# A change to a kernel

A Trainium2 kernel in Tile. Each change is traced through the code before it is run; then its result is given, and at the end why.

## The inputs

From the reference program:

~~~python
D_MODEL = 1024
BATCH = 1
SEQ = 512
DEPTH = 2
HEAD_DIM = 64
A_HEADS = 4
DILATED_PATTERNS = ((128, 1), (512, 4), (2048, 16))
WIN_BLOCK = 64
B_HEADS = 8
MLA_Q_LORA = 384
MLA_KV_LORA = 256
MLA_NOPE = 64
MLA_ROPE = 32
MLA_V = 64
ROPE_THETA = 10000.0
C_HEADS = 4
DIFF_QK = 32
DIFF_V = 64
D_FF = 2816
QUERY_BLOCK = 128
EPS = 1e-6
NEG_INF = -1e30
A_COLS = 3 * A_HEADS * HEAD_DIM
B_COLS = MLA_Q_LORA + MLA_KV_LORA + MLA_ROPE
C_COLS = 2 * (C_HEADS * 2 * DIFF_QK) + C_HEADS * DIFF_V
N_IN = A_COLS + B_COLS + C_COLS
D_MIX = A_HEADS * HEAD_DIM + B_HEADS * MLA_V + C_HEADS * DIFF_V
kernel_name = "hybrid_dilated_mla_diff_macaron_encoder"
_drawn_inputs = setup_inputs
def setup_inputs(seed: int = 0) -> dict:
    key = jax.random.key(seed)
    ks = iter(jax.random.split(key, 32))
    f32 = jnp.float32
    def dense(shape, fan_in):
        return jax.random.normal(next(ks), shape, f32) * (fan_in ** -0.5)
    def gain(shape):
        return 1.0 + 0.02 * jax.random.normal(next(ks), shape, f32)
    return {
        "x": jax.random.normal(next(ks), (BATCH, SEQ, D_MODEL), f32),
        "positions": jnp.broadcast_to(jnp.arange(SEQ, dtype=jnp.int32), (BATCH, SEQ)),
        "ffn1_norm": gain((DEPTH, D_MODEL)),
        "ffn1_w_gate": dense((DEPTH, D_MODEL, D_FF), D_MODEL),
        "ffn1_w_up": dense((DEPTH, D_MODEL, D_FF), D_MODEL),
        "ffn1_w_down": dense((DEPTH, D_FF, D_MODEL), D_FF),
        "mix_norm": gain((DEPTH, D_MODEL)),
        "w_in": dense((DEPTH, D_MODEL, N_IN), D_MODEL),
        "mla_q_norm": gain((DEPTH, MLA_Q_LORA)),
        "mla_w_uq": dense((DEPTH, MLA_Q_LORA, B_HEADS * (MLA_NOPE + MLA_ROPE)), MLA_Q_LORA),
        "mla_kv_norm": gain((DEPTH, MLA_KV_LORA)),
        "mla_w_ukv": dense((DEPTH, MLA_KV_LORA, B_HEADS * (MLA_NOPE + MLA_V)), MLA_KV_LORA),
        "diff_lambda_q1": 0.1 * jax.random.normal(next(ks), (DEPTH, DIFF_QK), f32),
        "diff_lambda_k1": 0.1 * jax.random.normal(next(ks), (DEPTH, DIFF_QK), f32),
        "diff_lambda_q2": 0.1 * jax.random.normal(next(ks), (DEPTH, DIFF_QK), f32),
        "diff_lambda_k2": 0.1 * jax.random.normal(next(ks), (DEPTH, DIFF_QK), f32),
        "diff_head_norm": gain((DEPTH, DIFF_V)),
        "w_out": dense((DEPTH, D_MIX, D_MODEL), D_MIX),
        "ffn2_norm": gain((DEPTH, D_MODEL)),
        "ffn2_w_gate": dense((DEPTH, D_MODEL, D_FF), D_MODEL),
        "ffn2_w_up": dense((DEPTH, D_MODEL, D_FF), D_MODEL),
        "ffn2_w_down": dense((DEPTH, D_FF, D_MODEL), D_FF),
        "final_norm": gain((D_MODEL,)),
    }
def setup_inputs(seed=0):
    import zlib
    import numpy as np
    out = dict(_drawn_inputs(seed))
    spreads = {}
    factors = {'ffn1_norm': 4.17,
     'mix_norm': 2.944,
     'mla_q_norm': 8.0,
     'mla_kv_norm': 8.0,
     'diff_lambda_k2': 4.032,
     'diff_head_norm': 5.375,
     'ffn2_norm': 5.408,
     'final_norm': 2.741}
    for name, (base, spread) in spreads.items():
        noise = np.random.default_rng([zlib.crc32(name.encode()), seed]).standard_normal(out[name].shape)
        drawn = base * np.exp(spread * noise) if base else spread * noise
        out[name] = __import__('jax').numpy.asarray(drawn.astype(out[name].dtype))
    for name, factor in factors.items():
        out[name] = (out[name] * factor).astype(out[name].dtype)
    return out
~~~

## The kernel

This version passes the check below.

~~~python
import math
from contextlib import ExitStack
from functools import partial
import numpy as np
import concourse.bass as bass
import concourse.tile as tile
from concourse import mybir
F32 = mybir.dt.float32
F32R = mybir.dt.float32r
I32 = mybir.dt.int32
AF = mybir.ActivationFunctionType
ALU = mybir.AluOpType
AX = mybir.AxisListType
P = 128
D = 1024
S = 512
DEPTH = 2
DFF = 2816
KD = D // P
QC = S // P
NJ = DFF // P
HJ = NJ // 2
EPS = 1e-6
A_SLOPE = [2.0 ** -(2 * i + 1) for i in range(4)]
C_SLOPE = [2.0 ** -(2 * i + 2) for i in range(4)]
BIG = 3.0e38
G_F1, G_MIX, G_F2, G_FIN, G_Q, G_KV, G_DH = 0, 16, 32, 48, 56, 62, 66
NG = 68
C_ID, C_BONES, C_ONES, C_INV, C_SGN, C_CSC, C_ASC = 0, 128, 256, 384, 385, 386, 388
NCONST = 390
def slowly(steps, n):
    for _ in steps:
        for _ in range(n):
            yield
def finish(steps):
    while True:
        try:
            next(steps)
        except StopIteration as e:
            return e.value
class Kern:
    def __init__(self, ctx, tc, io, out):
        self.tc = tc
        self.nc = tc.nc
        self.io = io
        self.out = out
        pool = lambda name, bufs, **kw: ctx.enter_context(tc.tile_pool(name=name, bufs=bufs, **kw))
        self.keep = pool("keep", 1)
        self.slots = pool("slots", 52)
        self.big = pool("big", 7)
        self.wraw = pool("wraw", 3)
        self.whi = pool("whi", 3)
        self.wlo = pool("wlo", 3)
        self.small = pool("small", 12)
        self.dram = pool("dram", 1, space=bass.MemoryType.DRAM)
        self.psum = pool("psum", 8, space=bass.MemoryType.PSUM)
        self.n = 0
        self.nd, self.ba = [], [[] for _ in range(4)]
        self.running = []
    def name(self, s):
        self.n += 1
        return f"{s}_{self.n}"
    def slot(self, s, dt=F32, parts=P):
        return self.slots.tile([parts, S], dt, tag="s", name=self.name(s))
    def pair(self, s):
        return self.slot(s + "h", F32R), self.slot(s + "l", F32R)
    def bigt(self, s, shape, dt=F32):
        return self.big.tile(shape, dt, tag="b", name=self.name(s))
    def ps(self, s):
        return self.psum.tile([P, S], F32, tag="ps", name=self.name(s))
    def col(self, s, n=1):
        return self.small.tile([P, n], F32, tag=f"c{n}", name=self.name(s))
    def start(self, steps):
        self.running.append(steps)
    def tick(self):
        for g in list(self.running):
            if next(g, 1):
                self.running.remove(g)
    def ticking(self, steps):
        for _ in steps:
            self.tick()
    def settle(self):
        while self.running:
            self.tick()
    def stream(self, blocks):
        self.blocks = blocks
        self.loaded = {}
        self.halves = {}
        self.nload = self.nsplit = self.nget = 0
        self.advance()
    def advance(self, ahead=1):
        nc = self.nc
        while self.nload < len(self.blocks) and self.nload < self.nget + 3:
            src = self.blocks[self.nload]
            t = self.wraw.tile(list(src.shape), F32, tag="w", name=self.name("wr"))
            nc.sync.dma_start(t, src)
            self.loaded[self.nload] = t
            self.nload += 1
        while self.nsplit < self.nload and self.nsplit < self.nget + 1 + ahead:
            t = self.loaded.pop(self.nsplit)
            hi = self.whi.tile(list(t.shape), F32R, tag="w", name=self.name("wh"))
            lo = self.wlo.tile(list(t.shape), F32R, tag="w", name=self.name("wl"))
            nc.scalar.copy(hi, t)
            nc.vector.tensor_tensor(lo, t, hi.bitcast(F32), ALU.subtract)
            self.halves[self.nsplit] = (hi, lo)
            self.nsplit += 1
    def weight(self, ahead=1):
        self.advance(ahead)
        w = self.halves.pop(self.nget)
        self.nget += 1
        return w
    def mm3(self, ps, a, b, first, last):
        mm = self.nc.tensor.matmul
        mm(ps, a[0], b[0], start=first, stop=False)
        mm(ps, a[0], b[1], start=False, stop=False)
        mm(ps, a[1], b[0], start=False, stop=last)
    class Norm:
        pass
    def norm_chunk(self, nm, src, gain, last):
        nc = self.nc
        if gain is not None:
            hi, lo = self.pair("xg")
            nc.scalar.activation(hi, src, AF.Copy, scale=gain)
        sq = self.slot("sq")
        nc.scalar.activation(sq, src, AF.Square)
        yield
        if gain is not None:
            nc.vector.scalar_tensor_tensor(lo, src, gain, hi.bitcast(F32), ALU.mult, ALU.subtract)
            nm.xg.append((hi, lo))
        if nm.acc is None:
            nm.acc = sq
        else:
            nc.gpsimd.tensor_tensor(nm.acc, nm.acc, sq, ALU.add)
        if last:
            yield
            if gain is None or nm.scale:
                nc.scalar.preload_act_table_set("natural_log_exp_and_others")
            r = yield from self.rstd_steps(nm.acc, self.ones, nm.dim)
            if nm.scale:
                nm.rs = self.slot("rs")
                nc.vector.tensor_scalar(nm.rs, r, nm.scale, None, ALU.mult)
            nm.r = r
    def new_norm(self, dim=D, scale=None):
        nm = Kern.Norm()
        nm.xg, nm.acc, nm.r, nm.rc, nm.dim, nm.scale = [], None, None, None, dim, scale
        return nm
    def rstd_steps(self, acc, ones, dim):
        nc = self.nc
        hi, lo = self.pair("ss")
        nc.scalar.copy(hi, acc)
        yield
        nc.vector.tensor_tensor(lo, acc, hi.bitcast(F32), ALU.subtract)
        yield
        ps = self.ps("ssq")
        nc.tensor.matmul(ps, ones, hi, start=True, stop=False)
        nc.tensor.matmul(ps, ones, lo, start=False, stop=True)
        yield
        v = self.slot("var")
        nc.vector.tensor_scalar(v, ps, 1.0 / dim, EPS, ALU.mult, ALU.add)
        yield
        y = self.slot("y")
        nc.scalar.activation(y, v, AF.Ln)
        nc.scalar.activation(y, y, AF.Exp, scale=-0.5)
        yield
        t = self.slot("nt")
        nc.vector.tensor_tensor(t, y, y, ALU.mult)
        nc.vector.tensor_tensor(t, t, v, ALU.mult)
        nc.vector.tensor_scalar(t, t, -0.5, 1.5, ALU.mult, ALU.add)
        r = self.slot("r")
        nc.vector.tensor_tensor(r, t, y, ALU.mult)
        return r
    def rstd(self, acc, ones, dim):
        return finish(self.rstd_steps(acc, ones, dim))
    def split_steps(self, src, s, scale=None, eng=None):
        hi, lo = self.pair(s)
        nc = self.nc
        if scale is None:
            nc.scalar.copy(hi, src)
            yield
            (eng or nc.vector).tensor_tensor(lo, src, hi.bitcast(F32), ALU.subtract)
        else:
            nc.scalar.activation(hi, src, AF.Copy, scale=scale)
            yield
            nc.vector.scalar_tensor_tensor(lo, src, scale, hi.bitcast(F32), ALU.mult, ALU.subtract)
        return hi, lo
    def rcol_steps(self, nm):
        nc = self.nc
        while nm.r is None:
            yield
        ps = self.ps("rc")
        for t in range(QC):
            nc.tensor.transpose(ps[:, t * P:(t + 1) * P], nm.r[:, t * P:(t + 1) * P], self.ident)
        yield
        c = self.col("rcol", 4)
        nc.vector.tensor_copy(c, ps.rearrange("p (t c) -> p t c", t=QC)[:, :, 0])
        nm.rc = c
    def setup(self):
        nc, io, keep = self.nc, self.io, self.keep
        self.x = []
        self.gains = keep.tile([P, NG], F32, name="gains")
        nc.scalar.dma_start(self.gains, io["gains"])
        for k in range(KD):
            t = self.slot("x")
            nc.scalar.dma_start(t, io["xT"][:, k, :])
            self.x.append(t)
        cst = keep.tile([P, NCONST], F32, name="cst")
        nc.scalar.dma_start(cst, io["consts"])
        self.ident = cst[:, C_ID:C_ID + P]
        self.cst = cst
        rep = keep.tile([P, 256], F32R, name="rep")
        nc.vector.tensor_copy(rep, cst[:, C_BONES:C_BONES + 256])
        self.bones = rep[:, 0:P]
        self.ones = rep[:, P:2 * P]
    def setup_angles(self):
        nc, io, keep = self.nc, self.io, self.keep
        cst = self.cst
        self.posr = keep.tile([P, S], I32, name="posr")
        nc.sync.dma_start(self.posr, io["pos"].partition_broadcast(P))
        self.posc = keep.tile([P, QC], I32, name="posc")
        nc.sync.dma_start(self.posc, io["posc"])
        ang = self.slot("ang")
        nc.vector.tensor_copy(ang, self.posr)
        nc.vector.tensor_scalar(ang, ang, cst[:, C_INV:C_INV + 1], None, ALU.mult)
        kk = self.slot("kk")
        magic = 1.5 * 2.0 ** 23
        nc.vector.tensor_scalar(kk, ang, 1.0 / (2 * math.pi), magic, ALU.mult, ALU.add)
        nc.vector.tensor_scalar(kk, kk, magic, None, ALU.subtract)
        c1 = 6.28125
        c2 = float(np.float32(np.floor((2 * math.pi - c1) * 2.0 ** 21) / 2.0 ** 21))
        c3 = 2 * math.pi - c1 - c2
        for c in (c1, c2, c3):
            nc.vector.scalar_tensor_tensor(ang, kk, -c, ang, ALU.mult, ALU.add)
        lim = 3.1415925
        nc.vector.tensor_scalar(ang, ang, lim, -lim, ALU.min, ALU.max)
        self.sinT = keep.tile([P, S], F32, name="sinT")
        self.cosT = keep.tile([P, S], F32, name="cosT")
        nc.scalar.activation(self.sinT, ang, AF.Sin)
        nc.vector.tensor_scalar(self.sinT, self.sinT, cst[:, C_SGN:C_SGN + 1], None, ALU.mult)
        nc.scalar.activation(kk, ang, AF.Sin, scale=0.5)
        nc.vector.tensor_tensor(kk, kk, kk, ALU.mult)
        nc.vector.tensor_scalar(self.cosT, kk, -2.0, 1.0, ALU.mult, ALU.add)
    def setup_bias(self, q):
        nc = self.nc
        d, f, nd = self.slot("di", I32), self.slot("df"), self.slot("nd")
        nc.gpsimd.tensor_tensor(d, self.posr, self.posc[:, q:q + 1].broadcast_to([P, S]), ALU.subtract)
        yield
        nc.vector.tensor_copy(f, d)
        nc.vector.scalar_tensor_tensor(nd, f, -1.0, f, ALU.mult, ALU.min)
        yield
        t = self.dram.tile([P, S], F32, name=f"nd{q}")
        nc.gpsimd.dma_start(t, nd)
        self.nd.append(t)
        for h in range(4):
            b = self.slot("bi")
            nc.gpsimd.dma_start(b, self.io["lncm"][h, :, q, :])
            yield
            nc.gpsimd.tensor_tensor(b, b, nd, ALU.add)
            t = self.dram.tile([P, S], F32, name=f"ba{h}_{q}")
            nc.gpsimd.dma_start(t, b)
            self.ba[h].append(t)
    def setup_all(self):
        self.setup_angles()
        for q in range(QC):
            yield
            yield from self.setup_bias(q)
    def ffn_blocks(self, l, f):
        out = []
        for h in range(2):
            for j in range(HJ):
                for g in range(2):
                    out.append(self.io["wgu"][l, f, h * HJ + j, :, g])
            for m in range(KD):
                out.append(self.io["wdn"][l, f, h, m, :, 0:6])
                out.append(self.io["wdn"][l, f, h, m, :, 6:11])
        return out
    def product(self, ps, w, rhs, ks, first, last, i0=0):
        for k in ks:
            self.mm3(ps, (w[0][:, k - i0, :], w[1][:, k - i0, :]), rhs[k], k == first, k == last)
            if k % 2:
                self.tick()
    def gate_steps(self, nm, pss, hi, lo):
        nc = self.nc
        while nm.r is None:
            yield
        t = self.slot("t1")
        nc.vector.tensor_tensor(t, pss[0], nm.r, ALU.mult)
        yield
        nc.scalar.activation(t, t, AF.Silu)
        yield
        nc.vector.tensor_tensor(t, pss[1], t, ALU.mult)
        yield
        nc.scalar.copy(hi, t)
        yield
        nc.vector.tensor_tensor(lo, t, hi.bitcast(F32), ALU.subtract)
    def down_steps(self, nm, m, ps, after):
        nc = self.nc
        t = self.slot("dt")
        nc.vector.tensor_tensor(t, ps, nm.rs, ALU.mult)
        nc.vector.tensor_tensor(self.x[m], self.x[m], t, ALU.add)
        yield
        if after:
            yield from after(m)
    def ffn(self, nm, after, task=None):
        for half in range(2):
            hh = [self.bigt("hh", [P, 4, S], F32R) for _ in range(3)]
            hl = [self.bigt("hl", [P, 4, S], F32R) for _ in range(3)]
            h = [(hh[k // 4][:, k % 4, :], hl[k // 4][:, k % 4, :]) for k in range(HJ)]
            for j in range(HJ):
                if j == 1 and task and half == 0:
                    self.start(slowly(task, 6))
                w = [self.weight()]
                pss = [self.ps("gu"), self.ps("gu")]
                self.product(pss[0], w[0], nm.xg, range(KD - 1), 0, KD - 1)
                w.append(self.weight())
                self.product(pss[1], w[1], nm.xg, range(KD - 1), 0, KD - 1)
                for g in range(2):
                    self.product(pss[g], w[g], nm.xg, [KD - 1], 0, KD - 1)
                self.start(self.gate_steps(nm, pss, *h[j]))
            if half == 1:
                nm.xg = None
            for m in range(KD):
                ps = self.ps("dn")
                for c in range(2):
                    w = self.weight()
                    self.product(ps, w, h, range(6 * c, 6 + 5 * c), 0, HJ - 1, 6 * c)
                self.start(self.down_steps(nm, m, ps, after if half == 1 else None))
    def scores(self, q, k, rows, qc):
        ps = self.ps("sc")
        c = slice(qc * P, (qc + 1) * P)
        self.mm3(ps, (q[0][rows, c], q[1][rows, c]), (k[0][rows, :], k[1][rows, :]), True, True)
        return ps
    def biased_max(self, ps, bias, scale):
        p, nm = self.slot("p"), self.col("nm")
        self.nc.vector.tensor_tensor_reduce(p, ps, bias, -scale, BIG, ALU.add, ALU.min, accum_out=nm)
        return p, p, nm, -1.0
    def plain_max(self, ps):
        nm = self.col("nm")
        self.nc.vector.tensor_reduce(nm, ps, AX.X, ALU.max, negate=True)
        return None, ps, nm, 1.0
    def exp(self, e):
        p, src, nm, scale = e
        if p is None:
            p = self.slot("p")
        s = self.col("s")
        self.nc.scalar.activation(p, src, AF.Exp, bias=nm, scale=scale, accum_out=s)
        return p, s
    def new_pt(self):
        return (self.bigt("pth", [P, QC, S], F32R), self.bigt("ptl", [P, QC, S], F32R))
    def turn(self, u, pt):
        nc = self.nc
        ps = self.ps("tr")
        for k in range(QC):
            c = slice(k * P, (k + 1) * P)
            nc.tensor.transpose(ps[:, c], u["p"][:, c], self.ident)
        c = slice(u["qc"] * P, (u["qc"] + 1) * P)
        u["t"] = (pt[0][:, :, c], pt[1][:, :, c], ps.rearrange("p (k c) -> p k c", k=QC))
    def turned_hi(self, u):
        hi, lo, src = u["t"]
        self.nc.scalar.copy(hi, src)
    def turned_lo(self, u):
        hi, lo, src = u["t"]
        self.nc.vector.tensor_tensor(lo, src, hi.bitcast(F32), ALU.subtract)
    def weigh(self, v, par, pt, o, odd, light):
        nc = self.nc
        ps = self.ps("av")
        c = slice(odd * P, (odd + 1) * P)
        for k in range(QC):
            nc.tensor.matmul(ps, v[:, par, k, c], pt[0][:, k, :], start=(k == 0), stop=False)
            nc.tensor.matmul(ps, v[:, par, k, c], pt[1][:, k, :], start=False, stop=(k == QC - 1))
        yield
        mine, other = (slice(64, 128), slice(0, 64)) if odd else (slice(0, 64), slice(64, 128))
        if light:
            t = self.slot("ot")
            nc.scalar.copy(t[mine, :], ps[other, :])
            nc.scalar.copy(o[mine, :], ps[mine, :])
            yield
            nc.gpsimd.tensor_tensor(o[mine, :], t[mine, :], o[mine, :], ALU.add)
        else:
            nc.scalar.copy(o[mine, :], ps[other, :])
            yield
            nc.vector.tensor_tensor(o[mine, :], ps[mine, :], o[mine, :], ALU.add)
        yield
    def put_v(self, v, kc, ps, rc):
        nc = self.nc
        src = ps.rearrange("p (a e c) -> p a e c", e=2, c=64)
        dst = v[:, :, kc, :].rearrange("p a (f c) -> p a f c", f=4)
        hi = dst[:, :, 0:4:3, :]
        lo = dst[:, :, 1:3, :]
        nc.scalar.activation(hi, src, AF.Copy, scale=rc)
        yield
        for e in range(2):
            nc.vector.scalar_tensor_tensor(lo[:, :, e, :], src[:, :, e, :], rc, hi[:, :, e, :].bitcast(F32),
                                           ALU.mult, ALU.subtract)
    def mix_blocks(self, l):
        io = self.io
        out = [io["wf"][l, t] for t in range(9, 13)]
        out += [io["wv"][l, :, 2 * i:2 * i + 2] for i in range(4)]
        out += [io["wf"][l, t] for t in range(4, 9)]
        out += [io["wkpe"][l]]
        out += [io["wf"][l, t] for t in range(4)]
        out += [io["wuq"][l, :, 4:6], io["wkvv"][l], io["wkvn"][l], io["wuq"][l, :, 0:2], io["wuq"][l, :, 2:4]]
        out += [io["wo"][l, m] for m in range(KD)]
        return out
    def project(self, nm, act, cols=P):
        w = self.weight()
        ps = self.ps("pj")
        for k in range(KD):
            self.mm3(ps[0:cols], (w[0][:, k, :], w[1][:, k, :]), nm.xg[k], k == 0, k == KD - 1)
            if k % 2:
                yield
        self.start(self.projected(nm, ps, act, cols))
    def projected(self, nm, ps, act, n):
        while nm.r is None:
            yield
        t = self.slot("pt")
        self.nc.vector.tensor_tensor(t[0:n], ps[0:n], nm.r[0:n], ALU.mult)
        yield
        yield from act(t)
    def rope_steps(self, t, n, s):
        nc = self.nc
        sh = self.slot("rsh")
        nc.vector.stream_shuffle(sh[0:n], t[0:n], list(range(16, 32)) + list(range(16)))
        yield
        nc.gpsimd.tensor_tensor(sh[0:n], sh[0:n], self.sinT[0:n], ALU.mult)
        nc.gpsimd.tensor_tensor(t[0:n], t[0:n], self.cosT[0:n], ALU.mult)
        nc.gpsimd.tensor_tensor(t[0:n], t[0:n], sh[0:n], ALU.add)
        yield
        hi, lo = self.pair(s)
        nc.scalar.copy(hi[0:n], t[0:n])
        yield
        nc.vector.tensor_tensor(lo[0:n], t[0:n], hi[0:n].bitcast(F32), ALU.subtract)
        return hi, lo
    def lam_steps(self, l, res):
        nc = self.nc
        lam_init = 0.8 - 0.6 * math.exp(-0.3 * l)
        lv = self.slot("lv")
        nc.sync.dma_start(lv[:, 0:128], self.io["lams"][l:l + 1, :].partition_broadcast(P))
        yield
        yield
        e = self.col("le", 2)
        lam = self.col("lam", 2)
        junk = self.slot("junk")
        for i in range(2):
            nc.vector.tensor_tensor_reduce(junk[:, 0:32], lv[:, 64 * i:64 * i + 32], lv[:, 64 * i + 32:64 * i + 64],
                                           1.0, 0.0, ALU.mult, ALU.add, accum_out=e[:, i:i + 1])
        yield
        nc.scalar.activation(e, e, AF.Exp)
        yield
        nc.vector.tensor_tensor(lam[:, 0:1], e[:, 1:2], e[:, 0:1], ALU.subtract)
        nc.vector.tensor_scalar(lam[:, 0:1], lam[:, 0:1], lam_init, None, ALU.subtract)
        nc.vector.tensor_scalar(lam[:, 1:2], self.gains[:, G_DH + l:G_DH + l + 1], 1.0 - lam_init, None, ALU.mult)
        res["nlam"], res["gdh"] = lam[:, 0:1], lam[:, 1:2]
    def mix(self, l, nm, after):
        nc, io = self.nc, self.io
        g = self.gains
        bt = {}
        ab, cb = {}, {}
        def keep_split(d, key, scale=None):
            def act(t):
                d[key] = yield from self.split_steps(t, key[0], scale)
            return act
        nq, nkv = self.new_norm(384, 96 ** -0.5), self.new_norm(256)
        def keep_norm(n, base, t, last):
            return lambda x: self.norm_chunk(n, x, g[:, base + t:base + t + 1], last)
        def keep_rope(t):
            bt["krot"] = yield from self.rope_steps(t, 32, "krot")
        self.start(self.rcol_steps(nm))
        for t in range(2):
            self.ticking(self.project(nm, keep_split(cb, ("q", t), self.cst[:, C_CSC + t:C_CSC + t + 1])))
        self.start(self.lam_steps(l, bt))
        for t in range(2):
            self.ticking(self.project(nm, keep_split(cb, ("k", t))))
        va = self.bigt("va", [P, 2, QC, 256], F32R)
        vc = self.bigt("vc", [P, 2, QC, 256], F32R)
        pv = [self.ps("pv") for _ in range(QC)]
        for i in range(4):
            w = self.weight()
            for t in range(QC):
                c = slice(t * P, (t + 1) * P)
                for kk in range(2):
                    k = 2 * i + kk
                    self.mm3(pv[t], (nm.xg[k][0][:, c], nm.xg[k][1][:, c]), (w[0][:, kk, :], w[1][:, kk, :]),
                             k == 0, k == KD - 1)
                if i == 3:
                    self.start(self.put_v(va, t, pv[t][:, 0:256], nm.rc[:, t:t + 1]))
                    self.start(self.put_v(vc, t, pv[t][:, 256:512], nm.rc[:, t:t + 1]))
                self.tick()
        def fill():
            for t in range(3):
                yield from self.project(nm, keep_norm(nq, G_Q + 3 * l, t, t == 2))
            for t in range(2):
                yield from self.project(nm, keep_norm(nkv, G_KV + 2 * l, t, t == 1))
            self.start(self.rcol_steps(nkv))
            yield from self.project(nm, keep_rope, 32)
            for t in range(2):
                yield from self.project(nm, keep_split(ab, ("q", t), self.cst[:, C_ASC + t:C_ASC + t + 1]))
            for t in range(2):
                yield from self.project(nm, keep_split(ab, ("k", t)))
            nm.xg = nm.acc = None
        filler = [fill()]
        mixed = {}
        outs = {}
        def middle(u):
            rs = []
            for p, s in u["e"]:
                ri = self.col("ri")
                nc.vector.reciprocal(ri, s)
                rs.append(ri)
            p = u["p"] = u["e"][0][0]
            if len(rs) == 2:
                nc.vector.tensor_tensor(rs[1], rs[1], bt["nlam"], ALU.mult)
            for (q, s), ri in zip(u["e"], rs):
                nc.gpsimd.tensor_scalar(q, q, ri, 1.0, ALU.mult, ALU.mult)
            if len(rs) == 2:
                nc.gpsimd.tensor_tensor(p, p, u["e"][1][0], ALU.add)
        def head_a(h):
            pr, odd = divmod(h, 2)
            rows = slice(64 * odd, 64 * odd + 64)
            st = {}
            def load(u):
                u["b"] = self.slot("bias")
                nc.sync.dma_start(u["b"], self.ba[h][u["qc"]])
            def front(u):
                u["e"] = [self.biased_max(self.scores(ab["q", pr], ab["k", pr], rows, u["qc"]), u["b"], A_SLOPE[h])]
            def post():
                if not odd:
                    outs["a", pr] = self.slot("oa")
                o = outs["a", pr]
                yield from self.weigh(va, pr, st["pt"], o, odd, True)
                if odd:
                    mixed[pr] = yield from self.split_steps(o, "ma", eng=nc.gpsimd)
            return st, load, front, post
        def head_c(h):
            pr, odd = divmod(h, 2)
            st = {}
            def load(u):
                u["b"] = self.slot("bias")
                nc.sync.dma_start(u["b"], self.nd[u["qc"]])
            def front(u):
                u["e"] = []
                for c in range(2):
                    rows = slice(64 * odd + 32 * c, 64 * odd + 32 * c + 32)
                    u["e"].append(self.biased_max(self.scores(cb["q", pr], cb["k", pr], rows, u["qc"]), u["b"], C_SLOPE[h]))
            def post():
                if not odd:
                    outs["c", pr] = self.slot("oc")
                o = outs["c", pr]
                yield from self.weigh(vc, pr, st["pt"], o, odd, False)
                if odd:
                    sq = self.slot("sq")
                    nc.scalar.activation(sq, o, AF.Square)
                    r = yield from self.rstd_steps(sq, self.bones, 64)
                    nc.vector.scalar_tensor_tensor(o, o, bt["gdh"], r, ALU.mult, ALU.mult)
                    yield
                    mixed[6 + pr] = yield from self.split_steps(o, "mc")
            return st, load, front, post
        def prep_v(t):
            w = bt["wv"]
            c = slice(t * P, (t + 1) * P)
            ps = self.ps("pv")
            for k in range(2):
                self.mm3(ps, (nkv.xg[k][0][:, c], nkv.xg[k][1][:, c]), (w[0][:, k, :], w[1][:, k, :]), k == 0, k == 1)
            yield
            for i in range(2):
                yield from self.put_v(bt["vb"][i], t, ps[:, 256 * i:256 * i + 256], nkv.rc[:, t:t + 1])
        def prep_rope(t):
            w = bt["wr"]
            ps = self.ps("qr")
            for k in range(3):
                self.mm3(ps, (w[0][:, t, k, :], w[1][:, t, k, :]), nq.xg[k], k == 0, k == 2)
            yield
            qt = self.slot("qt")
            nc.vector.tensor_tensor(qt, ps, nq.rs, ALU.mult)
            bt["qrot"].append((yield from self.rope_steps(qt, P, "qrot")))
        def prep_pair(pr):
            wk, wq, qrot, krot = bt["wk"], bt["wq", pr // 2], bt["qrot"], bt["krot"]
            ps = self.ps("qn")
            for k in range(3):
                self.mm3(ps, (wq[0][:, pr % 2, k, :], wq[1][:, pr % 2, k, :]), nq.xg[k], k == 0, k == 2)
            yield
            qe = self.slot("qe")
            nc.vector.tensor_tensor(qe, ps, nq.rs, ALU.mult)
            ps = self.ps("kn")
            for k in range(2):
                self.mm3(ps, (wk[0][:, pr, k, :], wk[1][:, pr, k, :]), nkv.xg[k], k == 0, k == 1)
            yield
            ke = self.slot("ke")
            nc.vector.tensor_tensor(ke, ps, nkv.r, ALU.mult)
            qe = yield from self.split_steps(qe, "qe", eng=nc.gpsimd)
            ke = yield from self.split_steps(ke, "ke", eng=nc.gpsimd)
            qo, ko = self.pair("qo"), self.pair("ko")
            for i in range(2):
                b = 64 * (pr % 2)
                for dst, src in ((qo[i][0:64], qe[i][64:128]), (ko[i][0:64], ke[i][64:128]),
                                 (qe[i][64:96], qrot[pr // 2][i][b:b + 32]),
                                 (qo[i][64:96], qrot[pr // 2][i][b + 32:b + 64]),
                                 (ke[i][64:96], krot[i][0:32]), (ko[i][64:96], krot[i][0:32])):
                    nc.sync.dma_start(dst.bitcast(F32), src.bitcast(F32))
            bt["qk", 2 * pr], bt["qk", 2 * pr + 1] = (qe, ke), (qo, ko)
        def head_b(h):
            pr, odd = divmod(h, 2)
            st = {}
            def front(u):
                q, k = bt["qk", h]
                u["e"] = [self.plain_max(self.scores(q, k, slice(0, 96), u["qc"]))]
            def post():
                if not odd:
                    outs["b", pr] = self.slot("ob")
                o = outs["b", pr]
                yield from self.weigh(bt["vb"][pr // 2], pr % 2, st["pt"], o, odd, True)
                if odd:
                    mixed[2 + pr] = yield from self.split_steps(o, "mb", eng=nc.gpsimd)
            return st, None, front, post
        units = []
        for hd in [head_c(h) for h in range(4)] + [head_a(h) for h in range(4)] + [head_b(h) for h in range(8)]:
            for qc in range(QC):
                units.append({"qc": qc, "head": hd})
        def prep_chain():
            while filler:
                yield
            bt["wr"] = self.weight(0)
            yield
            yield
            bt["wv"] = self.weight(0)
            bt["qrot"] = []
            for t in range(2):
                self.start(prep_rope(t))
                yield
            bt["vb"] = [self.bigt("vb", [P, 2, QC, 256], F32R) for _ in range(2)]
            for t in range(QC):
                self.start(prep_v(t))
                yield
            bt["wk"] = self.weight(0)
            yield
            for pr in range(4):
                if pr % 2 == 0:
                    bt["wq", pr // 2] = self.weight(0)
                    yield
                    yield
                while bt["i"] < 23 + 8 * pr or len(bt["qrot"]) < 2:
                    yield
                self.start(prep_pair(pr))
        self.start(prep_chain())
        n = len(units)
        FILL = lambda i: 3 if i < 0 else 2
        at = lambda j: units[j] if 0 <= j < n else None
        for i in range(-5, n + 4):
            bt["i"] = i
            u = at(i + 5)
            if u and u["head"][1]:
                u["head"][1](u)
            u = at(i + 1)
            if u:
                middle(u)
            u = at(i + 2)
            if u:
                u["e"] = [self.exp(e) for e in u["e"]]
            u = at(i - 1)
            if u:
                self.turned_lo(u)
            u = at(i + 3)
            if u:
                u["head"][2](u)
            u = at(i)
            if u:
                st = u["head"][0]
                if u["qc"] == 0:
                    st["pt"] = self.new_pt()
                self.turn(u, st["pt"])
                self.turned_hi(u)
            u = at(i - 2)
            if u and u["qc"] == QC - 1:
                self.start(u["head"][3]())
            for _ in range(FILL(i)):
                if filler and next(filler[0], 1):
                    filler.clear()
            self.tick()
        order = [0, 1, 6, 7, 2, 3, 4, 5]
        xs = {}
        def load_x(m):
            if m < KD:
                xs[m] = self.slot("x")
                nc.sync.dma_start(xs[m], self.xd[m])
        def add_steps(m, ps):
            nc.vector.tensor_tensor(xs[m], xs[m], ps, ALU.add)
            self.x[m] = xs[m]
            yield
            yield from after(m)
        for m in range(3):
            load_x(m)
        for m in range(KD):
            load_x(m + 3)
            w = self.weight()
            ps = self.ps("po")
            for i, k in enumerate(order):
                while k not in mixed:
                    self.tick()
                self.mm3(ps, (w[0][:, k, :], w[1][:, k, :]), mixed[k], i == 0, i == KD - 1)
                if i % 2:
                    self.tick()
            self.start(add_steps(m, ps))
    def run(self):
        nc, g = self.nc, self.gains_cols
        blocks = []
        for l in range(DEPTH):
            blocks += self.ffn_blocks(l, 0) + self.mix_blocks(l) + self.ffn_blocks(l, 1)
        self.setup()
        self.stream(blocks)
        self.xd = [self.dram.tile([P, S], F32, name=f"xd{k}") for k in range(KD)]
        nm = self.new_norm(scale=0.5)
        for k in range(KD):
            self.start(self.norm_chunk(nm, self.x[k], g(G_F1, k), k == KD - 1))
            self.tick()
        self.tick()
        def follow(base, scale=None, store=False):
            nxt = self.new_norm(scale=scale)
            def after(m):
                if store:
                    nc.sync.dma_start(self.xd[m], self.x[m])
                yield from self.norm_chunk(nxt, self.x[m], None if base is None else g(base, m), m == KD - 1)
                if store:
                    self.x[m] = None
            return nxt, after
        for l in range(DEPTH):
            nxt, after = follow(G_MIX + 8 * l, None, True)
            self.ffn(nm, after, self.setup_all() if l == 0 else None)
            nm = nxt
            nxt, after = follow(G_F2 + 8 * l, 0.5)
            self.mix(l, nm, after)
            nm = nxt
            nxt, after = follow(G_F1 + 8 * (l + 1), 0.5) if l + 1 < DEPTH else follow(None)
            self.ffn(nm, after)
            nm = nxt
        self.settle()
        for k in range(KD):
            o = self.slot("out")
            nc.vector.scalar_tensor_tensor(o, self.x[k], g(G_FIN, k), nm.r, ALU.mult, ALU.mult)
            nc.sync.dma_start(self.out[:, k, :], o)
    def gains_cols(self, base, k):
        return self.gains[:, base + k:base + k + 1]
def emit(tc, io, out):
    with ExitStack() as ctx, tc.manual_schedule():
        Kern(ctx, tc, io, out).run()
def host_layout(inp):
    f = {k: np.asarray(v) for k, v in inp.items()}
    ca = np.ascontiguousarray
    a = {}
    a["xT"] = ca(f["x"][0].T.reshape(KD, P, S).transpose(1, 0, 2))
    pos = f["positions"].astype(np.int32, copy=False)
    a["pos"] = ca(pos.reshape(1, S))
    a["posc"] = ca(pos.reshape(QC, P).T)
    def gu(w):
        return w.reshape(DEPTH, KD, P, NJ, P).transpose(0, 3, 2, 1, 4)
    a["wgu"] = ca(np.stack([np.stack([gu(f[n + "_w_gate"]), gu(f[n + "_w_up"])], axis=3)
                            for n in ("ffn1", "ffn2")], axis=1))
    a["wdn"] = ca(np.stack([f[n + "_w_down"].reshape(DEPTH, 2, HJ, P, KD, P).transpose(0, 1, 4, 3, 2, 5)
                            for n in ("ffn1", "ffn2")], axis=1))
    w = f["w_in"].reshape(DEPTH, KD, P, -1).transpose(0, 2, 1, 3)
    feats = [0, 128, 256, 384] + [768 + P * i for i in range(5)] + [1440 + P * i for i in range(4)]
    a["wf"] = ca(np.stack([w[..., c:c + P] for c in feats], axis=1))
    a["wkpe"] = ca(w[..., 1408:1440])
    a["wv"] = ca(np.concatenate([w[..., 512:768], w[..., 1952:2208]], axis=-1))
    uq = f["mla_w_uq"].reshape(DEPTH, 3, P, 8, 96)
    nope = uq[..., :64].reshape(DEPTH, 3, P, 4, P)
    rope = uq[..., 64:].reshape(DEPTH, 3, P, 2, P)
    a["wuq"] = ca(np.concatenate([nope, rope], axis=3).transpose(0, 2, 3, 1, 4))
    ukv = f["mla_w_ukv"].reshape(DEPTH, 2, P, 8, 128)
    a["wkvn"] = ca(ukv[..., :64].reshape(DEPTH, 2, P, 4, P).transpose(0, 2, 3, 1, 4))
    a["wkvv"] = ca(ukv[..., 64:].reshape(DEPTH, 2, P, 512).transpose(0, 2, 1, 3))
    a["wo"] = ca(f["w_out"].reshape(DEPTH, KD, P, KD, P).transpose(0, 3, 2, 1, 4))
    def cols(v):
        return v.reshape(-1, P).T
    dh = f["diff_head_norm"]
    a["gains"] = ca(np.concatenate([
        cols(f["ffn1_norm"]), cols(f["mix_norm"]), cols(f["ffn2_norm"]), cols(f["final_norm"]),
        cols(f["mla_q_norm"]), cols(f["mla_kv_norm"]), np.concatenate([dh, dh], axis=1).T], axis=1))
    a["lams"] = ca(np.concatenate([f["diff_lambda_q1"], f["diff_lambda_k1"],
                                   f["diff_lambda_q2"], f["diff_lambda_k2"]], axis=1))
    c = np.zeros((P, NCONST), np.float32)
    p = np.arange(P)
    c[:, C_ID:C_ID + P] = np.eye(P)
    c[:, C_BONES:C_BONES + P] = (p[:, None] // 64) == (p[None, :] // 64)
    c[:, C_ONES:C_ONES + P] = 1.0
    inv = np.float32(10000.0) ** (-np.arange(16, dtype=np.float32) / np.float32(16))
    c[:, C_INV] = inv[p % 16]
    c[:, C_SGN] = np.where(p % 32 < 16, -1.0, 1.0)
    for t in range(2):
        c[:, C_CSC + t] = [32 ** -0.5 / C_SLOPE[2 * t + i // 64] for i in range(P)]
        c[:, C_ASC + t] = [0.125 / A_SLOPE[2 * t + i // 64] for i in range(P)]
    a["consts"] = c
    d = np.abs(np.arange(S)[:, None] - np.arange(S)[None, :])
    n = (d <= 64) * 1 + ((d % 4 == 0) & (d <= 256)) * 1 + (d % 16 == 0) * 1
    ln = np.where(n > 0, np.log(np.maximum(n, 1)), -1e30).astype(np.float32)
    ln = ln.reshape(QC, P, S).transpose(1, 0, 2)
    a["lncm"] = np.stack([ln * np.float32(1.0 / s) for s in A_SLOPE])
    return a
def kernel(**inputs):
    import concourse.bacc as _bacc
    from concourse.bass_utils import run_bass_kernel_spmd as _run
    nc = _bacc.Bacc("TRN2", target_bir_lowering=False, num_devices=1)
    arrays, io = {}, {}
    for name, a in host_layout(inputs).items():
        arrays[f"in_{name}_dram"] = a
        io[name] = nc.dram_tensor(f"in_{name}_dram", a.shape, mybir.dt.from_np(a.dtype), kind="ExternalInput").ap()
    out = nc.dram_tensor("out_0_dram", (P, KD, S), F32, kind="ExternalOutput").ap()
    with tile.TileContext(nc) as tc:
        emit(tc, io, out)
    r = _run(nc, [arrays], core_ids=[0])
    y = r.results[0]["out_0_dram"]
    return np.ascontiguousarray(y.transpose(1, 0, 2).reshape(1, D, S).transpose(0, 2, 1))
~~~

## The check

Each version is built for the chip and then run in the instruction-level simulator with its race detector on. The run must end, and the outputs must be finite and agree with the reference within bounds. A version can fail by a data race, a semaphore race, a deadlock, NaN or inf, wrong values, a read of memory that it has not written, or a refusal by the build. The simulator fills memory that was never written with NaN and refuses most reads of bytes that still belong to an earlier tile. Tile gives a tile its slot at its first write; tiles of one tag take their slots in the order in which the code first writes them, while other ready work may be reordered; a deadlock over slots is found when the kernel is built.

## Change 1, to the kernel above

~~~diff
--- before.py
+++ after.py
@@ -397,8 +397,8 @@
         out += [io["wv"][l, :, 2 * i:2 * i + 2] for i in range(4)]
         out += [io["wf"][l, t] for t in range(4, 9)]
         out += [io["wkpe"][l]]
-        out += [io["wf"][l, t] for t in range(4)]
-        out += [io["wuq"][l, :, 4:6], io["wkvv"][l], io["wkvn"][l], io["wuq"][l, :, 0:2], io["wuq"][l, :, 2:4]]
+        out += [io["wf"][l, 0], io["wf"][l, 2], io["wuq"][l, :, 4:6], io["wf"][l, 1], io["wf"][l, 3]]
+        out += [io["wkvv"][l], io["wkvn"][l], io["wuq"][l, :, 0:2], io["wuq"][l, :, 2:4]]
         out += [io["wo"][l, m] for m in range(KD)]
         return out
     def project(self, nm, act, cols=P):
@@ -494,9 +494,21 @@
             yield from self.project(nm, keep_rope, 32)
             for t in range(2):
                 yield from self.project(nm, keep_split(ab, ("q", t), self.cst[:, C_ASC + t:C_ASC + t + 1]))
-            for t in range(2):
                 yield from self.project(nm, keep_split(ab, ("k", t)))
+                if t == 0:
+                    bt["wr"] = self.weight()
+                    for i in range(2):
+                        self.start(prep_rope(i))
+                        yield
+                        yield
             nm.xg = nm.acc = None
+            bt["wv"] = self.weight()
+            for t in range(QC):
+                self.start(prep_v(t))
+                yield
+            bt["wk"] = self.weight()
+            bt["wq", 0] = self.weight()
+            self.start(prep_pair(0))
         filler = [fill()]
         mixed = {}
         outs = {}
@@ -555,6 +567,8 @@
                     mixed[6 + pr] = yield from self.split_steps(o, "mc")
             return st, load, front, post
         def prep_v(t):
+            if t == 0:
+                bt["vb"] = [self.bigt("vb", [P, 2, QC, 256], F32R) for _ in range(2)]
             w = bt["wv"]
             c = slice(t * P, (t + 1) * P)
             ps = self.ps("pv")
@@ -564,6 +578,8 @@
             for i in range(2):
                 yield from self.put_v(bt["vb"][i], t, ps[:, 256 * i:256 * i + 256], nkv.rc[:, t:t + 1])
         def prep_rope(t):
+            if t == 0:
+                bt["qrot"] = []
             w = bt["wr"]
             ps = self.ps("qr")
             for k in range(3):
@@ -586,8 +602,12 @@
             yield
             ke = self.slot("ke")
             nc.vector.tensor_tensor(ke, ps, nkv.r, ALU.mult)
-            qe = yield from self.split_steps(qe, "qe", eng=nc.gpsimd)
-            ke = yield from self.split_steps(ke, "ke", eng=nc.gpsimd)
+            sq, sk = self.split_steps(qe, "qe", eng=nc.gpsimd), self.split_steps(ke, "ke", eng=nc.gpsimd)
+            next(sq)
+            next(sk)
+            yield
+            qe, ke = finish(sq), finish(sk)
+            yield
             qo, ko = self.pair("qo"), self.pair("ko")
             for i in range(2):
                 b = 64 * (pr % 2)
@@ -615,32 +635,6 @@
         for hd in [head_c(h) for h in range(4)] + [head_a(h) for h in range(4)] + [head_b(h) for h in range(8)]:
             for qc in range(QC):
                 units.append({"qc": qc, "head": hd})
-        def prep_chain():
-            while filler:
-                yield
-            bt["wr"] = self.weight(0)
-            yield
-            yield
-            bt["wv"] = self.weight(0)
-            bt["qrot"] = []
-            for t in range(2):
-                self.start(prep_rope(t))
-                yield
-            bt["vb"] = [self.bigt("vb", [P, 2, QC, 256], F32R) for _ in range(2)]
-            for t in range(QC):
-                self.start(prep_v(t))
-                yield
-            bt["wk"] = self.weight(0)
-            yield
-            for pr in range(4):
-                if pr % 2 == 0:
-                    bt["wq", pr // 2] = self.weight(0)
-                    yield
-                    yield
-                while bt["i"] < 23 + 8 * pr or len(bt["qrot"]) < 2:
-                    yield
-                self.start(prep_pair(pr))
-        self.start(prep_chain())
         n = len(units)
         FILL = lambda i: 3 if i < 0 else 2
         at = lambda j: units[j] if 0 <= j < n else None
@@ -671,6 +665,11 @@
             u = at(i - 2)
             if u and u["qc"] == QC - 1:
                 self.start(u["head"][3]())
+            if i >= 25 and i % 8 == 1 and i < 48:
+                pr = i // 8 - 2
+                if pr == 2:
+                    bt["wq", 1] = self.weight(0)
+                self.start(prep_pair(pr))
             for _ in range(FILL(i)):
                 if filler and next(filler[0], 1):
                     filler.clear()
~~~

### Trace

1. Hunks in order.
- `mix_blocks`: block order becomes wf0, wf2, wuq[4:6], wf1, wf3, wkvv, wkvn, wuq[0:2], wuq[2:4]. Pools `wraw`, `whi`, `wlo`, 3 buffers each.
- `fill`: q and k projections interleave. It now takes `wr`, `wv`, `wk` and `wq,0` with `self.weight()` (ahead=1), and starts `prep_rope`, `prep_v` and `prep_pair(0)`.
- `prep_v`, `prep_rope`: create `vb` (pool `big`, 7) and `qrot` at t == 0.
- `prep_pair`: the two splits run side by side.
- `prep_chain` goes. Pairs 1..3 start in the unit loop, and `wq,1` is taken with `weight(0)`.

2. Do blocks match their getters? After wkpe the gets are q0=wf0, k0=wf2, wr=wuq[4:6], q1=wf1, k1=wf3, wv=wkvv, wk=wkvn, wq0, wq1, then wo. The list agrees. Pairs start at i=25, 33, 41 with pr = 1, 2, 3, and `wq,1` is taken at pr=2. This closes.

3. Filler timing. `FILL` gives 3 nexts for i=-5..-1 (nexts 1-15), then 2 per i. Each project yields four times.
- q2 is projected from next 13 (i=-1), kv1 from 21 (i=2), krot from 25 (i=4).
- Next 33 (i=8) gets `wr` and starts rope 0; next 35 (i=9) starts rope 1.
- wf1 takes 37-40 and wf3 takes 41-44.
- Next 45 (i=14) gets `wv` and starts `prep_v(0)`. Nexts 46 and 47 (i=15) start 1 and 2. Next 48 (i=16) starts 3. Next 49 (i=16) gets `wk` and `wq,0` and starts `prep_pair(0)`.

4. Is `nq.rs` set before `prep_rope` uses it? `new_norm` never creates `rs`. The q2 chain needs nine ticks: product, hi/sq, lo/acc, ss hi, ss lo, matmul, var, Ln/Exp, r and rs. That is ticks -1..7. Rope 0 does its matmul in tick 8 and reads `nq.rs` in tick 9. Closed.

5. Is `nkv` ready? Its chain occupies ticks 2..10. `rcol_steps` transposes in tick 10 and sets `rc` in tick 11. `prep_v(0)` reads it in tick 15. `krot` is set in tick 8 and the `qrot` entries in ticks 12 and 13; `prep_pair(0)` needs them at tick 18 or later. Closed.

6. The `prep_pair` split: `next(sq)` and `next(sk)` run the scalar copies, then `finish` runs the GpSimd subtracts on SBUF slots and returns the pairs. Names and operands are legal; no PSUM goes to GpSimd.

7. Weight slots. Number wr=0, wf1=1, wf3=2, wkvv=3, wkvn=4, wuq0=5, wuq2=6. Getting n with ahead=1 splits n+1, which reuses the buffer of n-2.
- Get 2 (i=12) splits 3 over 0; rope matmuls were written in ticks 8 and 9, so this is fine.
- Get 3 splits 4 over 1, fine. Get 4 splits 5 over 2, fine.
- Get 5 (next 49, i=16) splits 6 over 3. Block 3 is wkvv, still to be read by `prep_v(3)`, whose first step runs only in tick 16, after next 49.

So `nc.scalar.copy(hi, t)` and its lo subtract for block 6 are written ahead of the last reader of the buffer they need. The removed chain used `weight(0)` there.

8. Does step 7 close a cycle by itself? Before `prep_v(3)`'s matmul PE has only scores(19) and turn(16), whose inputs were written before next 49. Psum tiles still held are turn16, pv0, pv1, pv2: four of eight. If engines run their own streams, PE reaches `prep_v(3)` and frees the buffer. This is an inversion, not alone a proven cycle.

9. The `big` pool, 7 buffers. `prep_v(0)` runs its matmul in tick 14, hi of vb0 in tick 15, lo of vb0 and hi of vb1 in tick 16. Head 3 (units 12..15) has its `weigh` started at i=17, so vc and pt3 are read until tick 17. Unit 16 calls `new_pt` at i=16.
First writes: va, vc, pth3 (i=12), ptl3 (i=13), vb0 (tick 15), pth4 (`turned_hi`, i=16), vb1 (tick 16). pt2 was last read in tick 13. That is seven live.
At i=17 `self.turned_lo(u)` for unit 16 first writes ptl4, the eighth. A buffer comes only from vc, pth3 or ptl3, and all three wait on head 3's `weigh`, written in tick 17, later than `turned_lo(16)`.

10. How did the old chain stand? Its ten projects end at next 41, i=12. The chain gets `wv` in tick 14 and starts `prep_v(0)` in tick 16; matmul in 17, first vb write in 18. By then the tick-17 `weigh` is written and vc and pt3 can go. The old code therefore never needed an eighth buffer here; the change moves vb three ticks earlier.

11. Can PE reach the `weigh` of head 3 while VectorE is stuck at `turned_lo(16)`? In the written order VectorE's later instructions cannot pass `turned_lo(16)`. PE next has scores(20), turn(17), then in tick 17 `prep_pair(0)`'s kn matmul, since that task was started at i=16 and stands ahead of the `weigh` task.
Psum tiles with a VectorE reader at or after `turned_lo(16)`:
- turn16, by that instruction itself.
- pv0, whose second half's lo is in tick 17; pv1 and pv2, first lo in tick 17; pv3, still later.
- qn, written in tick 16, read by `nc.vector.tensor_tensor(qe, ps, nq.rs, ALU.mult)` in tick 17.
- sc20, read by `tensor_tensor_reduce` after `turned_lo(16)`.
- turn17, read by `turned_lo` at i=18.

That is eight, the whole `psum` pool (`pool("psum", 8, ...)`). The kn tile is a ninth and the `av` tile a tenth, and first writes of tag `ps` keep code order.

12. The cycle: ptl4 waits for a `big` buffer; that waits for `weigh` of head 3; that waits behind kn for a psum buffer; all eight wait for VectorE work behind ptl4's write. Would reordering break it? Only if the builder moved VectorE instructions ahead of `turned_lo(16)`. `emit` uses `tc.manual_schedule()`, whose latitude is not printed.

13. Remaining places. wo0 and wo1 are split after pair 3 (i=41), so wk and wq0 have been read. The raw buffer of n-1 is already split when n+2 loads. `nm.xg = None` comes after the last project. All close.

14. Weighing. Data flow, names and block order hold. Two allocations come ahead of the reads that free their buffers: block 6 over wkvv at i=16, and ptl4 at i=17. The second closes a cycle through full PSUM when the written order is kept. The forecast is a deadlock over slots, found at build; the doubt is how freely ready work is reordered.

Verdict before the run: it deadlocks (chance of passing: 13 in 100).

### Result

The version deadlocked.

~~~text
DeadlockException: Deadlock detected!
Tile ptl_844_4197 (needed by I-4249, InstTensorTensor from kernel.py::362) is waiting for a slot of tag 'b' of pool 'big' (bufs=7); all of that tag's slots are held by pth_783_3992, pth_843_4196, ptl_784_3993, va_475_2863, vb_822_4130, vb_823_4131, vc_476_2864.
Tile kn_865_4281 (needed by I-4282, InstMatmult from kernel.py::114) is waiting for a slot of tag 'ps' of pool 'psum' (bufs=8); all of that tag's slots are held by pv_824_4132, pv_835_4167, pv_836_4174, pv_853_4225, qn_854_4232, sc_858_4250, tr_845_4198, tr_861_4257.
If the tiles on a line above must be live at the same time, raise bufs= for their tag or give some of them another tag.
  line 805, in kernel: with tile.TileContext(nc) as tc:
~~~

## Trying a fix

Steps 9 to 12 found this fault: ptl_844, the eighth tile of `big`, and kn_865, the ninth of `psum`, wait on each other. The V preparation must start no earlier than i=17, one chunk per unit, which also removes the inversion of step 7.

~~~diff
--- before.py
+++ after.py
@@ -503,7 +503,10 @@
                         yield
             nm.xg = nm.acc = None
+            while bt["i"] < 17:
+                yield
             bt["wv"] = self.weight()
             for t in range(QC):
                 self.start(prep_v(t))
+                yield
                 yield
             bt["wk"] = self.weight()
~~~

The first vb write moves to tick 18, after head 3's `weigh`, so `big` holds at most seven. `prep_v(3)` reads wkvv in tick 20, before block 6 is split at i=21. Pair 0 ends in tick 25, ahead of its scores at i=29. PSUM near tick 22 counts about seven of eight. The new risk is the `slots` pool, near 50 of 52 around tick 27 because pairs start earlier than before; a pass is likelier. Chance of passing: 80 in 100.

The patched version passed the check.

The run confirms that the later start and the second `yield` together are enough; it was not run on a chip. The patch cures the fault but gives up the V preparation's head start, and pair 0 moves from i=16 to i=21. "must start no earlier than i=17" is false for the slots: a start at i=16 first writes vb1 in tick 18, after `weigh`. No run tested the start at i=16, or the later start without the second `yield`; removing the inversion of step 7 does not need that `yield`, because `prep_v(3)` would read wkvv in tick 18 and block 6 would be split at i=19.

## Why change 1 failed

The rule comes from the task's slot rule and the message: tiles of one tag are first written in written order, and a slot frees only after its tile's last access, here a read. In the passing kernel the `prep_v(0)` that `prep_chain` started first wrote vb in tick 18, after head 3's `weigh` in tick 17.

The build stops while ordering instructions, so no program exists.

The trace in hindsight. The forecast was right, by the real cause. Steps 9 and 11 decided it.

Step 5 is false in "`prep_pair(0)` needs them at tick 18 or later": `bt["krot"]` is looked up in tick 16 and the rope DMAs are written in tick 20. Since `krot` is set in tick 8 and `qrot` is full by tick 13, its closure stands.

Step 12's doubt about reordering is settled for this case: the cycle was not broken. The early split of block 6 in step 7 is not in the message; in the patched version `prep_v(3)` reads wkvv in tick 20, before that split at i=21.

To carry over. When a task that first-writes long-lived tiles is moved earlier in an interleaved schedule, count the live tiles of its tag at each later first write, then check whether the read that frees a slot is written behind another allocation, here a PSUM tile, whose slots wait on the stalled engine.
